# A change to a kernel

A Trainium2 kernel in raw Bass. Each change is traced through the code before it is run; then its result is given, and at the end why.

## The inputs

From the reference program:

~~~python
D_MODEL = 1024
BATCH = 1
SEQ = 512
DEPTH = 2
GRID_W = 64
CTX_LEN = 256
HEAD_DIM = 64
D_MIX = D_MODEL
W_SC = D_MIX // 4
W_CF = D_MIX // 4
W_GA = D_MIX // 4
W_WA = D_MIX - W_SC - W_CF - W_GA
N_HEADS_GA = W_GA // HEAD_DIM
N_KV_GA = N_HEADS_GA // 2
N_HEADS_WA = W_WA // HEAD_DIM
N_KV_WA = N_HEADS_WA // 2
SC_WIDTH = 3
CF_WIDTH = 31
WINDOW = 128
BLOCK = 128
ROPE_THETA = 10000.0
N_GROUPS = 4
N_PER_GROUP = 8
N_EXPERTS = N_GROUPS * N_PER_GROUP
TOP_K = 2
D_EXPERT = D_MODEL // 2
MOE_BLOCK = 128
NORM_EPS = 1e-6
NEG = -1e30
PROJ_SIZES = (W_SC, W_SC, W_SC, 2 * W_CF,
              W_GA, N_KV_GA * HEAD_DIM, N_KV_GA * HEAD_DIM,
              W_WA, N_KV_WA * HEAD_DIM, N_KV_WA * HEAD_DIM)
D_IN = sum(PROJ_SIZES)
kernel_name = 'hybrid_head_group_flow_block'
_drawn_inputs = setup_inputs
def setup_inputs(seed: int = 0) -> dict:
    key = jax.random.key(seed)
    ks = iter(jax.random.split(key, 27))
    L, D = DEPTH, D_MODEL
    def nrm(shape, scale):
        return jax.random.normal(next(ks), shape, jnp.float32) * scale
    def gain(shape):
        return 1.0 + nrm(shape, 0.05)
    return {
        'x': nrm((BATCH, SEQ, D), 1.0),
        'c': nrm((BATCH, D), 1.0),
        'ctx': nrm((BATCH, CTX_LEN, D), 1.0),
        'c_ctx': nrm((D,), 1.0),
        'mod_w': nrm((L, D, 6 * D), 0.5 * D ** -0.5),
        'mod_b': nrm((L, 6 * D), 0.02),
        'norm1_g': gain((L, D)),
        'norm2_g': gain((L, D)),
        'w_in': nrm((L, D, D_IN), D ** -0.5),
        'conv_a_w': nrm((L, SC_WIDTH, W_SC), SC_WIDTH ** -0.5),
        'conv_b_w': nrm((L, CF_WIDTH, W_CF), CF_WIDTH ** -0.5),
        'conv_b_b': nrm((L, W_CF), 0.02),
        'ln_b_g': gain((L, W_CF)),
        'ln_b_b': nrm((L, W_CF), 0.02),
        'qn_c_g': gain((L, HEAD_DIM)),
        'kn_c_g': gain((L, HEAD_DIM)),
        'qn_d_g': gain((L, HEAD_DIM)),
        'kn_d_g': gain((L, HEAD_DIM)),
        'sink_d': nrm((L, N_HEADS_WA), 0.5),
        'w_out': nrm((L, D_MIX, D), D_MIX ** -0.5),
        'rg_w': nrm((L, D, N_GROUPS), D ** -0.5),
        'rg_b': nrm((L, N_GROUPS), 0.01),
        're_w': nrm((L, D, N_EXPERTS), D ** -0.5),
        're_b': nrm((L, N_EXPERTS), 0.01),
        'e_gate': nrm((L, N_EXPERTS, D, D_EXPERT), D ** -0.5),
        'e_up': nrm((L, N_EXPERTS, D, D_EXPERT), D ** -0.5),
        'e_down': nrm((L, N_EXPERTS, D_EXPERT, D), D_EXPERT ** -0.5),
    }
def setup_inputs(seed=0):
    import zlib
    import numpy as np
    out = dict(_drawn_inputs(seed))
    spreads = {}
    factors = {'ctx': 2.824,
     'conv_b_b': 7.803,
     'ln_b_g': 5.269,
     'ln_b_b': 8.0,
     'qn_c_g': 8.0,
     'kn_c_g': 8.0,
     'qn_d_g': 8.0,
     'kn_d_g': 8.0,
     'sink_d': 8.0,
     'rg_b': 52.759,
     're_b': 6.211}
    for name, (base, spread) in spreads.items():
        noise = np.random.default_rng([zlib.crc32(name.encode()), seed]).standard_normal(out[name].shape)
        drawn = base * np.exp(spread * noise) if base else spread * noise
        out[name] = __import__('jax').numpy.asarray(drawn.astype(out[name].dtype))
    for name, factor in factors.items():
        out[name] = (out[name] * factor).astype(out[name].dtype)
    return out
~~~

## The kernel

This version passes the check below. Parts that the changes do not touch are left out, as marked.

~~~python
from contextlib import ExitStack
import concourse.bass as bass
from concourse import mybir
F32 = mybir.dt.float32
I32 = mybir.dt.int32
U32 = mybir.dt.uint32
ACT = mybir.ActivationFunctionType
ALU = mybir.AluOpType
AX = mybir.AxisListType
P = 128
D = 1024
KD = D // P
S = 512
C = 256
DEPTH = 2
XT, CT = S // P, C // P
NT = XT + CT
TOK = S + C
HD = 64
SCALE = HD ** -0.5
W_SC, W_CF, TAPS_A, TAPS_B = 256, 256, 3, 31
NG, NPG = 4, 8
NE = NG * NPG
DE = 512
B = 64
# ... lines 26 to 51 left out
def steps_before_attention(layer):
# ... lines 53 to 56 left out
    mod = [("mod", n) for n in range(12 * DEPTH)]
    steps, mod = mod[:MOD_FIRST], mod[MOD_FIRST:]
    for n, step in enumerate(conv + qkv):
        beside = 2 if n == 9 else 0 if n in (14, 15, 21) else 1
        steps += [step, *mod[:beside]]
        mod = mod[beside:]
    return steps
MOD_FIRST = 4
# ... lines 65 to 76 left out
        if chunk_of(layer, step) not in chunks:
# ... lines 78 to 82 left out
def hybrid_flow_block(nc, x, ctx_tokens, conditions, consts, smalls, rows, w_mod, w_in, w_out, w_router,
                      e_gate, e_up, e_down, out):
    stack = ExitStack()
    with stack:
# ... lines 87 to 90 left out
        def sems(name):
            return [sem(f"{name}{layer}") for layer in range(DEPTH)]
        h2_dram = [nc.dram_tensor(f"h2_dram{l}", ((TOK, S)[l] * 2, D // 2), F32, kind="Internal").ap() for l in range(DEPTH)]
        y_dram = [nc.dram_tensor(f"y_dram{l}", ((2 * (TOK, S)[l] + B) * 2, D // 2), F32, kind="Internal").ap() for l in range(DEPTH)]
        ring = sb("ring", [P, SLOTS, SLOT])
        xres = sb("xres", [P, NT, D])
        r1 = sb("r1", [P, 6144])
        r2 = sb("r2", [P, 6144])
        r3 = sb("r3", [P, 6144])
        const = sb("const", [P, N_CONST])
        small = sb("small", [P, DEPTH, N_SMALL])
        row = sb("row", [P, DEPTH, N_ROW])
        cond = sb("cond", [P, KD, 32])
        mod_row = sb("mod_row", [P, 512])
        mod = sb("mod", [P, DEPTH, 6 * KD, 2])
        amp = sb("amp", [P, 2, KD])
        ssq = sb("ssq", [P, NT])
        rstd = sb("rstd", [P, NT])
        qk_sum = sb("qk_sum", [P, 8])
        qk_std = sb("qk_std", [P, 8])
        qk_rstd = sb("qk_rstd", [P, 8])
        inverse = mod_row[:, 0:2 * P].rearrange("p (b n) -> p b n", b=2)
        inv_rows = mod_row[:, 2 * P:3 * P]
# ... lines 114 to 120 stand in the diff
        h2T = r1[:, 0:2048].rearrange("p (b k t) -> p b k t", b=2, k=KD)
        h2_tok = r1[:, 2048:4096].rearrange("p (b n) -> p b n", b=2)
        scratch = r1[:, 4096:5120].rearrange("p (b n) -> p b n", b=2)
        catT = r2[:, :].rearrange("p (k t) -> p k t", k=8)
        glu_w = 15 + S + 15 + C + 15
        glu = r2[:, 3072:3072 + 2 * glu_w].rearrange("p (i t) -> p i t", i=2)
        square = r2[:, 3072:3072 + 1536].rearrange("p (i t) -> p i t", i=2)
        qk = r2[:, 4704:5088]
        qk_tmp = r2[:, 5088:5472]
        ln_std = r2[:, 3072:3072 + TOK]
        xg = r2[:, 0:512]
        xgT = r2[:, 1024:1536].rearrange("p (j h t) -> p j h t", j=4, h=2)
        silu = r2[:, 1536:1792]
        hid = r2[:, 1792:2048]
        hidT = r2[:, 2048:2304].rearrange("p (j h t) -> p j h t", j=2, h=2)
        y_rows = r2[:, 2560:3072]
        xn = r3[:, :].rearrange("p (i n) -> p i n", i=NT)
        v_tok = r3[:, 0:1536].rearrange("p (i n) -> p i n", i=NT)
        qT = r3[:, 1536:4608].rearrange("p (i t) -> p i t", i=4)
        kT = r3[:, 4608:6144].rearrange("p (i t) -> p i t", i=2)
        cx_w = 1 + S + 1 + C + 1
        cx = r3[:, 1536:1536 + 2 * cx_w].rearrange("p (i t) -> p i t", i=2)
        conv_a = r3[:, 4608:6144].rearrange("p (i t) -> p i t", i=2)
# ... lines 144 to 152 stand in the diff
                n *= d
            v = r3[:, first:first + n]
            if len(dims) == 2:
                v = v.rearrange("p (a b) -> p a b", a=dims[0])
            if len(dims) == 3:
                v = v.rearrange("p (a b c) -> p a b c", a=dims[0], b=dims[1])
            return v
# ... lines 160 to 165 left out
        ident, ones = cst("ident"), cst("ones")
# ... lines 167 to 172 left out
        ps = stack.enter_context(nc.psum_tensor("ps", [P, 8, 512], F32))
        ps_flat = ps[:, :, :].rearrange("p b n -> p (b n)")
        consts_in = sem("consts_in")
        x_in = sem("x_in")
        first_half, second_half = sem("first_half"), sem("second_half")
        vec = sem("vector_step")
        act_step = sem("scalar_step")
        cond_ready = sem("cond_ready")
        mod_psum = sems("mod_psum")
# ... lines 182 to 188 stand in the diff
        qk_scaled, qk_ready, qkT_psum, qkT_ready = sems("qk_scaled"), sems("qk_ready"), sems("qkT_psum"), sems("qkT_ready")
        conv_done, ln_psum, ln_centred, ln_sq = sems("conv_done"), sems("ln_psum"), sems("ln_centred"), sems("ln_sq")
        ln_stds, ln_done = sems("ln_stds"), sems("ln_done")
        s_psum, neg_max, exp_done, sink_exp = sems("s_psum"), sems("neg_max"), sems("exp_done"), sems("sink_exp")
        pT_psum, pT_ready, o_psum, o_ready = sems("pT_psum"), sems("pT_ready"), sems("o_psum"), sems("o_ready")
        keys_zeroed, keys_padded = sems("keys_zeroed"), sems("keys_padded")
        inv_ready = sems("inv_ready")
        amp_ready, bc_psum, bc_ready = sems("amp_ready"), sems("bc_psum"), sems("bc_ready")
        out_psum, out_read, x_mid = sems("out_psum"), sems("out_read"), sems("x_mid")
        h2_ready, h2_stored = sems("h2_ready"), sems("h2_stored")
        h2T_psum, h2T_ready, logit_psum = sems("h2T_psum"), sems("h2T_ready"), sems("logit_psum")
        router_in = sem("router_in")
        route_exp, route_ask = sems("route_exp"), sems("route_ask")
        chosen, rank_psum, onehots, list_psum, route_done = (sems("chosen"), sems("rank_psum"), sems("onehots"),
                                                             sems("list_psum"), sems("route_done"))
        idx_copied, gathered, scattered = sems("idx_copied"), sems("gathered"), sems("scattered")
        gate_psum, up_psum, silu_ready, hid_ready = sems("gate_psum"), sems("up_psum"), sems("silu_ready"), sems("hid_ready")
        xgT_psum, xgT_ready, hidT_psum, hidT_ready = sems("xgT_psum"), sems("xgT_ready"), sems("hidT_psum"), sems("hidT_ready")
        y_psum, y_ready = sems("y_psum"), sems("y_ready")
        y_loaded = [sem(f"y_loaded_tile{i}_") for i in range(NT)]
        y_scaled, y_weighted, x_done = sems("y_scaled"), sems("y_weighted"), sems("x_done")
        out_stored = sem("out_stored")
        def tiles_of(layer):
            return NT if layer == 0 else XT
        def streams_of(layer):
            return [(0, 0, S), (1, S, C)][:2 if layer == 0 else 1]
        def key_tiles(layer, group, i):
            if i >= XT:
# ... lines 217 to 239 left out
        def turned_bank(n):
            return 7 if n < MOD_CONV else 1
        def slot_ap(n, width=512):
            return ring[:, n % SLOTS, 0:8 * width].rearrange("p (k n) -> p k n", k=8)
# ... lines 244 to 323 left out
        def _(pe):
# ... lines 325 to 327 left out
            def mod_sums(n):
                wait_chunk(chunk_index(0, ("mod", n)))
                if n >= 2:
                    pe.wait_ge(mod_rows, n - 1 if n <= MOD_CONV else n)
                w = slot_ap(chunk_index(0, ("mod", n)))
                for k in range(2):
                    for g in range(4):
                        mm = pe.matmul(ps[32 * g:32 * g + 32, mod_bank(n), :], cond[:, 2 * g + k, :], w[:, 2 * g + k, :],
                                       start=(k == 0), stop=(k == 1), tile_position=(0, 32 * g))
                mm.then_inc(mod_psum[n // 12], 1)
            def mod_turn(n):
                pe.wait_ge(mod_rows, n + 1)
                for t in range(4):
                    at = 8 * n + 2 * t
                    mm = pe.matmul(ps[:, turned_bank(n), at:at + 2], mod_row[:, t * P:(t + 1) * P], cst("select"),
# ... lines 343 to 364 stand in the diff
                    pe.wait_ge(conv_act[layer], at - 1)
                w = slot_ap(n, width)
                col = ct * P - first
# ... lines 368 to 374 stand in the diff
                pe.wait_ge(qk_ready[layer], u + 1)
                if u >= 2:
                    pe.wait_ge(qkT_ready[layer], u - 1)
                elif layer == 0:
                    pe.wait_ge(mod_rows, MOD_CONV)
                    pe.wait_ge(mod_ready, 3)
                for r in range(2 if is_full(layer, i) else 0):
                    pe.transpose(ps[:, 6 + u % 2, r * P:(r + 1) * P], qk[:, r * P:(r + 1) * P], ident)
                pe.transpose(ps[:, 6 + u % 2, 2 * P:3 * P], qk[:, 256:384], ident).then_inc(qkT_psum[layer], 1)
            def qkv_projection(layer, u):
                i = u % NT
                n = chunk_index(layer, ("qkv", u))
                if i == 0:
                    wait_chunk(n)
                if u >= 2:
                    pe.wait_ge(qk_scaled[layer], u - 1)
                elif layer == 0 and u == 1:
# ... lines 392 to 398 stand in the diff
                    qk_transposes(layer, u - 1)
            def ln_sums(layer, which):
                if which == 0:
                    pe.wait_ge(conv_done[layer], 2 * len(streams_of(layer)))
                    src = catT[:, 2:4, :]
                else:
                    pe.wait_ge(ln_sq[layer], 2)
                    src = square
                for j, t0, tn in streams_of(layer):
                    for i in range(2):
                        mm = pe.matmul(ps[:, 2 + j, 0:tn], ones, src[:, i, t0:t0 + tn], start=(i == 0), stop=(i == 1))
                mm.then_inc(ln_psum[layer], 1)
            def scores(layer, u, unit):
# ... lines 412 to 420 left out
                if w:
# ... lines 422 to 424 left out
                    if group == 1 and i < XT - 1:
# ... lines 426 to 429 left out
                pe.matmul(ps[:, bank + 1, 0:C], q, kT_pad[:, group, kv, S:TOK], start=True, stop=True).then_inc(s_psum[layer], 1)
            def attend(layer, u, unit, last_pT):
                i, group, kv, r = unit
                a, b = key_tiles(layer, group, i)
                tiles = list(range(a, b)) + list(range(XT, NT))
# ... lines 435 to 438 left out
                for n in range(len(tiles)):
                    at = 512 - w + n * P
                    mm = pe.transpose(ps_flat[:, 2048 + at:2048 + at + P], prob[:, u % 2, at:at + P], ident)
                mm.then_inc(pT_psum[layer], 1)
            def weigh(layer, pair, unit):
                i, group, kv, _ = unit
                a, b = key_tiles(layer, group, i)
                tiles = list(range(a, b)) + list(range(XT, NT))
# ... lines 447 to 450 left out
                for n, t in enumerate(tiles):
                    at = 512 - w + n * P
                    for r in range(2):
                        mm = pe.matmul(ps[r * HD:(r + 1) * HD, 6 + pair % 2, 0:P],
# ... lines 455 to 458 left out
                pe.transpose(ps[:, 6 + pair % 2, P:2 * P], inverse[:, pair % 2, :], ident).then_inc(o_psum[layer], 1)
# ... lines 460 to 477 left out
            def broadcast(layer, b):
                _, column, _, j = bc_list(layer)[b]
                if column is None:
                    pe.wait_ge(amp_ready[layer], 4)
                if b >= 2:
                    pe.wait_ge(bc_ready[layer], b - 1)
                for k in range(KD):
                    value = amp[:, j, k:k + 1] if column is None else mod[:, layer, column + k, j:j + 1]
                    mm = pe.transpose(ps_flat[:, bc_bank(b) * 512 + k * P:bc_bank(b) * 512 + (k + 1) * P],
                                      value.to_broadcast([P, P]), ident)
                mm.then_inc(bc_psum[layer], 1)
            def h2_transposes(layer, i):
# ... lines 490 to 492 left out
                for k in range(KD):
                    mm = pe.transpose(ps_flat[:, 2048 + k * P:2048 + (k + 1) * P], h2_tok[:, i % 2, k * P:(k + 1) * P], ident)
                mm.then_inc(h2T_psum[layer], 1)
            def logits(layer, i):
# ... lines 497 to 499 left out
                for k in range(KD):
                    mm = pe.matmul(ps[:, 6, i * 36:(i + 1) * 36], h2T[:, i % 2, k, :], router_w[:, k, :],
                                   start=(k == 0), stop=(k == KD - 1))
                mm.then_inc(logit_psum[layer], 1)
            def out_projection(layer):
# ... lines 505 to 510 left out
                for u in range(2 * tiles):
# ... lines 512 to 522 left out
                    mm.then_inc(out_psum[layer], 1)
# ... lines 524 to 535 left out
            def ranks(layer):
# ... lines 537 to 539 left out
                pe.matmul(ps[:, 0, 0:tiles * NE], cst("before"), picked[:, 0:tiles, :], start=True, stop=False)
# ... lines 541 to 544 left out
                mm.then_inc(rank_psum[layer], 1)
            def lists(layer):
# ... lines 547 to 551 left out
                mm.then_inc(list_psum[layer], 1)
            def experts(layer):
                def in_transposes():
                    for j in range(4):
                        mm = pe.transpose(ps[:, 4, j * P:(j + 1) * P], xg[:, j * P:(j + 1) * P], ident)
                    mm.then_inc(xgT_psum[layer], 1)
                def side_by_side(bank, width, x, w, k, last):
                    for g in range(2):
                        mm = pe.matmul(ps[g * B:(g + 1) * B, bank, 0:width], x, w[:, k, g * width:(g + 1) * width],
# ... lines 561 to 564 left out
                with pe.Fori(0, NE // 2) as pair:
                    for odd in range(2):
# ... lines 567 to 570 left out
                        with pe.Fori(first, end) as q:
                            pe.wait_ge(xgT_ready[layer], q + 1)
                            pe.wait_ge(first_half, loaded(n) + PAIR * pair)
                            for k in range(KD):
                                if k == KD // 2:
                                    pe.wait_ge(second_half, loaded(n) + PAIR * pair)
                                mm = side_by_side(0, DE // 2, xgT[:, k % 4, k // 4, :], gate, k, KD - 1)
                            mm.then_inc(gate_psum[layer], 1)
                            pe.wait_ge(first_half, loaded(n + 1) + PAIR * pair)
                            for k in range(KD):
                                if k == KD // 2:
                                    pe.wait_ge(second_half, loaded(n + 1) + PAIR * pair)
                                mm = side_by_side(1, DE // 2, xgT[:, k % 4, k // 4, :], up, k, KD - 1)
                            mm.then_inc(up_psum[layer], 1)
# ... lines 585 to 587 left out
                            for j in range(2):
                                mm = pe.transpose(ps[:, 2, j * P:(j + 1) * P], hid[:, j * P:(j + 1) * P], ident)
                            mm.then_inc(hidT_psum[layer], 1)
# ... lines 591 to 593 left out
                            for k in range(4):
                                if k == 2:
                                    pe.wait_ge(second_half, loaded(n + 2) + PAIR * pair)
                                mm = side_by_side(3, D // 2, hidT[:, k % 2, k // 2, :], down, k, 3)
                            mm.then_inc(y_psum[layer], 1)
            pe.wait_ge(consts_in, 80)
            pe.wait_ge(cond_ready, 1)
            for layer in range(DEPTH):
# ... lines 602 to 625 left out
                if layer == 0:
                    pe.wait_ge(mod_ready, 4)
# ... lines 628 to 638 left out
        def _(ve):
            steps = [0]
            def own(ins):
                steps[0] += 1
                ins.then_inc(vec, 1)
            def settle(back=0):
                ve.wait_ge(vec, steps[0] - back)
            def amplitude(layer, name, column, before):
                for j in range(2):
                    ins = nc.vector.scalar_tensor_tensor(out=amp[:, j, :], in0=mod[:, layer, column:column + KD, j],
                                                         scalar=1.0, in1=sml(layer, name), op0=ALU.add, op1=ALU.mult)
                    ins.then_inc(amp_ready[layer], 1)
                ve.wait_ge(amp_ready[layer], before + 2)
            def mod_copy(layer, first, end, n, turned):
                ve.wait_ge(mod_turned, turned)
                bias = sml(layer, "mod_b")[:, 4 * first:4 * end].unsqueeze(2).to_broadcast([P, 4 * (end - first), 2])
                at = 8 * (12 * layer + first)
# ... lines 656 to 673 stand in the diff
                        ins = nc.vector.memset(pads[0][:, :, at:at + pads[2]], 0.0)
                ins.then_inc(pads_ready[layer], 1)
                ve.wait_ge(pads_ready[layer], 1)
            def conv_a_group(layer):
                w = sml(layer, "conv_a")
                for i in range(2):
                    ve.wait_ge(conv_act[layer], CONV_ACT[2 + i])
                    ve.wait_ge(conv_psum[layer], CONV_AT[4 + i] + 1)
                    for j, t0, tn in streams_of(layer):
                        at = t0 + 1 + j
                        ins = nc.vector.tensor_tensor(cx[:, i, at:at + tn], cx[:, i, at:at + tn],
                                                      ps[:, (i % 2) * 2 + j, 0:tn], ALU.mult)
                    ins.then_inc(conv_mul[layer], 1)
                for i in range(2):
                    ve.wait_ge(conv_mul[layer], i + 1)
                    for tap in range(TAPS_A):
                        for j, t0, tn in streams_of(layer):
                            src = cx[:, i, t0 + j + tap:t0 + j + tap + tn]
                            dst = conv_a[:, i, t0:t0 + tn]
                            wt = w[:, i * TAPS_A + tap:i * TAPS_A + tap + 1]
                            if tap == 0:
                                own(nc.vector.tensor_scalar(dst, src, wt, None, ALU.mult))
                            else:
                                own(nc.vector.scalar_tensor_tensor(out=dst, in0=src, scalar=wt, in1=dst,
                                                                   op0=ALU.mult, op1=ALU.add))
                        settle()
                    for j, t0, tn in streams_of(layer):
                        own(nc.vector.tensor_tensor(catT[:, i, t0:t0 + tn], catT[:, i, t0:t0 + tn],
                                                    conv_a[:, i, t0:t0 + tn], ALU.mult))
            def glu_product(layer):
                for i in range(2):
                    ve.wait_ge(conv_act[layer], CONV_ACT[8 + i])
                    for j, t0, tn in streams_of(layer):
                        at = t0 + 15 * (1 + j)
# ... lines 708 to 710 left out
            def conv_b_tap(layer, tap):
                w = sml(layer, "conv_b")
                ns = len(streams_of(layer))
                for i in range(2):
                    if tap:
                        settle(0 if tap == TAPS_B - 1 else ns)
                    for j, t0, tn in streams_of(layer):
# ... lines 718 to 724 left out
                        ins = nc.vector.scalar_tensor_tensor(out=dst, in0=src, scalar=wt, in1=dst,
                                                             op0=ALU.mult, op1=ALU.add)
                        if tap == TAPS_B - 1:
                            ins.then_inc(conv_done[layer], 1)
                        else:
                            own(ins)
            def rotate(layer, u):
                group, i = divmod(u, NT)
                full = is_full(layer, i)
                c0 = 0 if full else 256
# ... lines 735 to 738 left out
                nc.vector.tensor_reduce(qk_sum[:, h0:6], qk_tmp[:, c0:384].rearrange("p (h d) -> p h d", d=HD),
                                        AX.X, ALU.add).then_inc(qk_sums[layer], 1)
# ... lines 741 to 752 left out
                nc.vector.tensor_tensor(heads[:, nh - 2:nh, :], bank[:, nh - 2:nh, :],
                                        qk_rstd[:, 4:6].unsqueeze(2).to_broadcast([P, 2, HD]),
                                        ALU.mult).then_inc(qk_scaled[layer], 1)
# ... lines 756 to 760 left out
                ins = nc.vector.tensor_tensor(heads[:, nh - 2:nh, :], heads[:, nh - 2:nh, :],
                                              gains[:, HD:2 * HD].unsqueeze(1).to_broadcast([P, 2, HD]), ALU.mult)
                if i >= XT:
                    ins.then_inc(qk_ready[layer], 1)
# ... lines 765 to 778 left out
                nc.vector.tensor_tensor(qk[:, :], qk[:, :], qk_tmp[:, :], ALU.add).then_inc(qk_ready[layer], 1)
# ... lines 780 to 786 left out
            def ln_centre(layer):
                ve.wait_ge(ln_psum[layer], 1)
                for i in range(2):
                    for j, t0, tn in streams_of(layer):
                        ins = nc.vector.scalar_tensor_tensor(out=catT[:, 2 + i, t0:t0 + tn], in0=ps[:, 2 + j, 0:tn],
                                                             scalar=-1.0 / W_CF, in1=catT[:, 2 + i, t0:t0 + tn],
                                                             op0=ALU.mult, op1=ALU.add)
                ins.then_inc(ln_centred[layer], 1)
            def ln_scale(layer):
# ... lines 796 to 799 left out
                for i in range(2):
                    nc.vector.tensor_tensor(catT[:, 2 + i, 0:n], catT[:, 2 + i, 0:n], ln_std[:, 0:n],
                                            ALU.mult).then_inc(ln_centred[layer], 1)
            def unit_max(layer, u, unit):
# ... lines 804 to 810 left out
                if group == 0:
                    ins = nc.vector.tensor_scalar(stat[:, u % 4, 0:1], stat[:, u % 4, 3:4], -SCALE, None, ALU.mult)
                else:
                    h = 2 * kv + r
                    ins = nc.vector.tensor_scalar(stat[:, u % 4, 0:1], stat[:, u % 4, 3:4], -SCALE,
                                                  nsink[:, layer, h:h + 1], ALU.mult, ALU.min)
                ins.then_inc(neg_max[layer], 1)
# ... lines 818 to 828 left out
            def pair_out(layer, pair, unit):
# ... lines 830 to 833 left out
                nc.vector.tensor_tensor(catT[:, 4 + 2 * group + kv, i * P:(i + 1) * P], ps[:, 6 + pair % 2, 0:P],
                                        inv_rows[:, :], ALU.mult).then_inc(o_ready[layer], 1)
# ... lines 836 to 846 left out
            def residual(layer, u):
                tiles = tiles_of(layer)
                c, i = divmod(u, tiles)
                j = 0 if i < XT else 1
                ve.wait_ge(out_psum[layer], u + 1)
                if u == 0:
                    ve.wait_ge(bc_ready[layer], bc_before(layer, "sh2"))
                cols = slice(c * 512, (c + 1) * 512)
                if u >= 2:
                    ve.wait_ge(x_mid[layer], u - 1)
                nc.vector.tensor_tensor(scratch[:, u % 2, :], ps[:, u % 2, :], g1_b[:, j, cols], ALU.mult).then_inc(out_read[layer], 1)
                ve.wait_ge(out_read[layer], u + 1)
# ... lines 859 to 865 stand in the diff
                settle()
                if i >= 2:
                    ve.wait_ge(h2T_psum[layer], i - 1)
                    ve.wait_ge(h2_stored[layer], 16 * (i - 1))
                own(nc.vector.scalar_tensor_tensor(out=h2_tok[:, i % 2, :], in0=xres[:, i, :], scalar=rstd[:, i:i + 1],
                                                   in1=amp2_b[:, j, :], op0=ALU.mult, op1=ALU.mult))
                settle()
                nc.vector.tensor_tensor(h2_tok[:, i % 2, :], h2_tok[:, i % 2, :], sh2_b[:, j, :],
                                        ALU.add).then_inc(h2_ready[layer], 1)
            def route(layer):
# ... lines 876 to 941 left out
                nc.vector.tensor_tensor(picked, one[0], one[1], ALU.add).then_inc(chosen[layer], 1)
# ... lines 943 to 990 left out
                for a in range(2 * t):
                    c, i = divmod(a, t)
                    own(nc.vector.tensor_scalar(hot_r[:, a, :], cst("slot"), dest_r[:, c, i:i + 1], None, ALU.is_equal))
                    nc.vector.tensor_scalar(hot_q[:, a, :], cst("slot")[:, 0:B], dest_q[:, c, i:i + 1], value[:, c, i:i + 1],
                                            ALU.is_equal, ALU.mult).then_inc(onehots[layer], 1)
# ... lines 996 to 1014 left out
                nc.vector.tensor_scalar(list_scatter[:, 0:MAXB + 1], empty[:, 0:MAXB + 1], 2.0, half, ALU.mult,
                                        ALU.add).then_inc(route_done[layer], 1)
                settle()
            def experts(layer):
# ... lines 1019 to 1024 left out
                with ve.Fori(0, blocks) as q:
                    ve.wait_ge(silu_ready[layer], q + 1)
                    ve.wait_ge(up_psum[layer], q + 1)
                    nc.vector.tensor_tensor(hid, silu, ps[:, 1, 0:256], ALU.mult).then_inc(hid_ready[layer], 1)
# ... lines 1029 to 1033 left out
            def combine(layer, i):
                j = 0 if i < XT else 1
                y = y_pair[i]
                ve.wait_ge(y_loaded[i], 16 * (layer + 1))
                ve.wait_ge(y_scaled[layer], i + 1)
                own(nc.vector.scalar_tensor_tensor(out=y[:, 0, :], in0=y[:, 1, :], scalar=gates[:, 1, i:i + 1],
                                                   in1=y[:, 0, :], op0=ALU.mult, op1=ALU.add))
                settle()
                nc.vector.tensor_tensor(y[:, 0, :], y[:, 0, :], g2_b[:, j, :], ALU.mult).then_inc(y_weighted[layer], 1)
# ... lines 1043 to 1058 stand in the diff
                    conv_b_tap(layer, tap)
                conv_a_group(layer)
                if layer == 0:
                    mod_copy(0, MOD_FIRST, 12, turned_bank(MOD_FIRST), MOD_CONV)
                    mod_copy(1, 0, MOD_CONV - 12, turned_bank(MOD_FIRST), MOD_CONV)
                for u in range(QKV_UNITS):
                    if layer == 0 and u == QKV_UNITS - 1:
                        mod_copy(1, MOD_CONV - 12, 12, turned_bank(MOD_CONV), 24)
# ... lines 1067 to 1074 left out
                amplitude(layer, "norm2", 4 * KD, 2)
                attention(layer)
                tiles = tiles_of(layer)
                for u in range(2 * tiles):
                    if u > tiles:
                        norm2(layer, u - tiles - 1)
                    residual(layer, u)
# ... lines 1082 to 1089 stand in the diff
            def own(ins):
                steps[0] += 1
                ins.then_inc(act_step, 1)
# ... lines 1093 to 1121 stand in the diff
                    ac.wait_ge(mod_turned, n)
                nc.scalar.copy(mod_row[:, :], ps[:, mod_bank(n), :]).then_inc(mod_rows, 1)
            def conv_copies(layer, tiles):
                for ct in tiles:
                    ac.wait_ge(conv_psum[layer], CONV_AT[ct] + 1)
                    if ct == 6:
                        ac.wait_ge(pads_ready[layer], 1)
                    i = ct % 2
                    for j, t0, tn in streams_of(layer):
                        src = ps[:, i * 2 + j, 0:tn]
                        if ct < 2:
                            ins = nc.scalar.copy(catT[:, i, t0:t0 + tn], src)
                        elif ct < 4:
                            ins = nc.scalar.copy(cx[:, i, t0 + 1 + j:t0 + 1 + j + tn], src)
                        elif ct < 8:
                            ins = nc.scalar.copy(glu[:, i, t0 + 15 * (1 + j):t0 + 15 * (1 + j) + tn], src)
                        else:
                            ins = nc.scalar.activation(catT[:, 2 + i, t0:t0 + tn], src, ACT.Sigmoid)
                    ins.then_inc(conv_act[layer], 1)
            def qkv_copies(layer, u):
                group, i = divmod(u, NT)
                full = is_full(layer, i)
                c0 = 0 if full else 256
# ... lines 1145 to 1151 left out
                nc.scalar.activation(qk_tmp[:, c0:384], ps[:, 4 + u % 2, c0:384], ACT.Square).then_inc(qk_square[layer], 1)
                ac.wait_ge(qk_sums[layer], u + 1)
                nc.scalar.activation(qk_std[:, h0:6], qk_sum[:, h0:6], ACT.Sqrt, bias=eps,
                                     scale=1.0 / HD).then_inc(qk_stds[layer], 1)
            def ln_squares(layer):
                n = S + (C if layer == 0 else 0)
                ac.wait_ge(ln_centred[layer], 1)
                for i in range(2):
                    nc.scalar.activation(square[:, i, 0:n], catT[:, 2 + i, 0:n], ACT.Square).then_inc(ln_sq[layer], 1)
            def ln_roots(layer):
                n = S + (C if layer == 0 else 0)
                ac.wait_ge(ln_psum[layer], 2)
                nc.scalar.activation(ln_std[:, 0:n], ps_flat[:, 1024:1024 + n], ACT.Sqrt, bias=eps,
                                     scale=1.0 / W_CF).then_inc(ln_stds[layer], 1)
            def ln_silu(layer):
                n = S + (C if layer == 0 else 0)
                for i in range(2):
                    ac.wait_ge(ln_centred[layer], i + 2)
                    nc.scalar.activation(catT[:, 2 + i, 0:n], catT[:, 2 + i, 0:n], ACT.Silu,
                                         bias=sml(layer, "ln_b")[:, i:i + 1],
                                         scale=sml(layer, "ln_g")[:, i:i + 1]).then_inc(ln_done[layer], 1)
            def unit_exp(layer, u, unit):
# ... lines 1174 to 1182 left out
                nc.scalar.activation(prob[:, u % 2, 512 - w:TOK], ps_flat[:, base + 512 - w:base + TOK], ACT.Exp,
                                     bias=stat[:, u % 4, 0:1], scale=SCALE,
                                     accum_out=stat[:, u % 4, 1:2]).then_inc(exp_done[layer], 1)
                if group == 1:
                    h = 2 * kv + r
                    nc.scalar.activation(stat[:, u % 4, 2:3], row[:, layer, 4 * HD + h:4 * HD + h + 1], ACT.Exp,
                                         bias=stat[:, u % 4, 0:1]).then_inc(sink_exp[layer], 1)
            def unit_pT(layer, u, unit):
# ... lines 1191 to 1196 left out
                nc.scalar.copy(probT[:, u % 2, 512 - w:TOK], ps_flat[:, 2048 + 512 - w:2048 + TOK]).then_inc(pT_ready[layer], 1)
# ... lines 1198 to 1215 left out
            def store_broadcasts(layer, first, end):
                for b in range(first, end):
                    _, _, dst, j = bc_list(layer)[b]
                    ac.wait_ge(bc_psum[layer], b + 1)
                    at = bc_bank(b) * 512
                    if dst is g2_b:
                        ac.wait_ge(logit_psum[layer], tiles_of(layer))
                    nc.scalar.copy(dst[:, j, :], ps_flat[:, at:at + 1024]).then_inc(bc_ready[layer], 1)
            def norm2(layer, i):
                tiles = tiles_of(layer)
                ac.wait_ge(x_mid[layer], tiles + i + 1)
# ... lines 1227 to 1231 left out
                nc.scalar.activation(rstd[:, i:i + 1], ssq[:, i:i + 1], ACT.Sqrt, bias=eps, scale=1.0 / D).then_inc(rms_std[layer], 1)
            def store_h2T(layer, i):
# ... lines 1234 to 1236 left out
                nc.scalar.copy(h2T[:, i % 2, :, :].rearrange("p k t -> p (k t)"), ps_flat[:, 2048:3072]).then_inc(h2T_ready[layer], 1)
            def experts(layer):
                ac.wait_ge(route_done[layer], 1)
                blocks = ac.value_load(blk_table[0:1, NE:NE + 1], min_val=1, max_val=MAXB)
                nc.scalar.copy(silu[:, 0:1], ssq[:, 0:1]).then_inc(y_ready[layer], 1)
# ... lines 1242 to 1254 left out
                    ac.wait_ge(scattered[layer], 16 * q)
                    rows_out()
            def combine(layer, i):
                y = y_pair[i][:, 0, :]
                ac.wait_ge(y_loaded[i], 16 * (layer + 1))
                nc.scalar.activation(y, y, ACT.Copy, scale=gates[:, 0, i:i + 1]).then_inc(y_scaled[layer], 1)
# ... lines 1261 to 1274 stand in the diff
                    if kind == "qkv":
                        qkv_copies(layer, n)
                        if n == LN_MEAN + 1:
                            ln_squares(layer)
                        if n == LN_VAR:
                            ln_roots(layer)
# ... lines 1281 to 1284 left out
                tiles = tiles_of(layer)
                for i in range(tiles):
# ... lines 1287 to 1289 left out
                store_h2T(layer, tiles - 1)
                store_broadcasts(layer, bc_before(layer, "g2"), len(bc_list(layer)))
                ac.wait_ge(route_ask[layer], 1)
                nc.scalar.activation(part(1092, NT, NG + 1)[:, 0:tiles, :], part(1062, NT, NG + 1)[:, 0:tiles, :],
                                     ACT.Exp).then_inc(route_exp[layer], 1)
                experts(layer)
                if layer == DEPTH - 1:
                    for i in range(tiles):
                        combine(layer, i)
        @block.gpsimd
        def _(po):
            count = po.alloc_register("count")
            count_in = po.alloc_register("count_in")
            po.dma_start(xres[:, 0:XT, :], x.rearrange("o (i p) n -> p (o i) n", p=P)).then_inc(x_in, 16)
            po.dma_start(xres[:, XT:NT, :], ctx_tokens.rearrange("o (i p) n -> p (o i) n", p=P)).then_inc(x_in, 16)
            for layer in range(DEPTH):
                tiles = tiles_of(layer)
# ... lines 1307 to 1360 left out
                for i in range(tiles):
                    po.wait_ge(y_weighted[layer], i + 1)
                    nc.gpsimd.tensor_tensor(xres[:, i, :], xres[:, i, :], y_pair[i][:, 0, :], ALU.add).then_inc(x_done[layer], 1)
                    if layer == DEPTH - 1:
                        po.wait_ge(x_done[layer], i + 1)
                        po.dma_start(out[0, i * P:(i + 1) * P, :], xres[:, i, :]).then_inc(out_stored, 16)
            po.wait_ge(out_stored, 16 * XT)
# ... lines 1368 to 1384 left out
    ac = (token % GRID_W).astype(np.float32)[:, None] * inv
# ... lines 1386 to 1407 left out
    for layer in range(DEPTH):
# ... lines 1409 to 1434 left out
~~~

## The check

Each version is built for the chip and then run in the instruction-level simulator with its race detector on. The run must end, and the outputs must be finite and agree with the reference within bounds. A version can fail by a data race, a semaphore race, a deadlock, NaN or inf, wrong values, a read of memory that it has not written, or a refusal by the build. The simulator fills memory that was never written with NaN and refuses most reads of bytes that still belong to an earlier tile.

## Change 1, to the kernel above

~~~diff
--- before.py
+++ after.py
@@ -114,7 +114,7 @@
         stat = sb("stat", [P, 4, 4])
         nsink = sb("nsink", [P, DEPTH, 4])
         router_w = sb("router_w", [P, KD, NG + NE])
-        h1T = r1[:, :].rearrange("p (k t) -> p k t", k=KD)
+        h1T = r1[:, :].rearrange("p (i k t) -> p i k t", i=NT, k=KD)
         prob = r1[:, 0:1536].rearrange("p (b n) -> p b n", b=2)
         probT = r1[:, 1536:3072].rearrange("p (b n) -> p b n", b=2)
         kT_pad = r1[:, 3072:6144].rearrange("p (g kv t) -> p g kv t", g=2, kv=2)
@@ -144,9 +144,9 @@
         g1_b = r3[:, 0:2048].rearrange("p (j n) -> p j n", j=2)
         amp2_b = r3[:, 2048:4096].rearrange("p (j n) -> p j n", j=2)
         sh2_b = r3[:, 4096:6144].rearrange("p (j n) -> p j n", j=2)
-        g2_b = r1[:, 0:2048].rearrange("p (j n) -> p j n", j=2)
+        g2_b = r1[:, 4096:6144].rearrange("p (j n) -> p j n", j=2)
         y_pair = [v.rearrange("p (c n) -> p c n", c=2) for v in (
-            r1[:, 2048:4096], r1[:, 4096:6144], r2[:, 0:2048], r2[:, 2048:4096], r2[:, 4096:6144], r3[:, 4096:6144])]
+            r1[:, 0:2048], r1[:, 2048:4096], r2[:, 0:2048], r2[:, 2048:4096], r2[:, 4096:6144], r3[:, 4096:6144])]
         def part(first, *dims):
             n = 1
             for d in dims:
@@ -182,7 +182,7 @@
         mod_rows, mod_turned, mod_ready = sem("mod_rows"), sem("mod_turned"), sem("mod_ready")
         xn_ready = sems("xn_ready")
         rms_std = sems("rms_std")
-        h1_psum, h1_lat, h1_ctx = sems("h1_psum"), sems("h1_lat"), sems("h1_ctx")
+        h1_psum, h1_act, h1_vec = sems("h1_psum"), sems("h1_act"), sems("h1_vec")
         conv_psum, conv_act, conv_mul = sems("conv_psum"), sems("conv_act"), sems("conv_mul")
         pads_ready = sems("pads_ready")
         qkv_psum, qk_square, qk_sums, qk_stds = sems("qkv_psum"), sems("qk_square"), sems("qk_sums"), sems("qk_stds")
@@ -343,22 +343,22 @@
                                    start=True, stop=True)
                 mm.then_inc(mod_turned, 1)
             def h1_transposes(layer):
-                pe.wait_ge(xn_ready[layer], NT)
-                for k in range(KD):
-                    if k >= 2:
-                        pe.wait_ge(h1_lat[layer], k - 1)
-                        pe.wait_ge(h1_ctx[layer], k - 1)
-                    for i in range(NT):
-                        mm = pe.transpose(ps_flat[:, (k % 2) * 1024 + i * P:(k % 2) * 1024 + (i + 1) * P],
-                                          xn[:, i, k * P:(k + 1) * P], ident)
+                for i in range(NT):
+                    pe.wait_ge(xn_ready[layer], i + 1)
+                    if i >= 2:
+                        pe.wait_ge(h1_act[layer], i - 1)
+                        pe.wait_ge(h1_vec[layer], i - 1)
+                    for k in range(KD):
+                        at = i % 2 * 1024 + k * P
+                        mm = pe.transpose(ps_flat[:, at:at + P], xn[:, i, k * P:(k + 1) * P], ident)
                     mm.then_inc(h1_psum[layer], 1)
             def conv_projection(layer, ct):
                 _, _, first, width = chunk_of(layer, ("conv", ct))
                 n = chunk_index(layer, ("conv", ct))
                 at = CONV_AT[ct]
                 if at == 0:
-                    pe.wait_ge(h1_lat[layer], KD)
-                    pe.wait_ge(h1_ctx[layer], KD)
+                    pe.wait_ge(h1_act[layer], NT)
+                    pe.wait_ge(h1_vec[layer], NT)
                 if at % 4 == 0:
                     wait_chunk(n)
                 if at >= 2:
@@ -368,7 +368,7 @@
                 for j, t0, tn in streams_of(layer):
                     for k in range(KD):
                         mm = pe.matmul(ps[:, (ct % 2) * 2 + j, 0:tn], w[:, k, col:col + P],
-                                       h1T[:, k, t0:t0 + tn], start=(k == 0), stop=(k == KD - 1))
+                                       h1T[:, t0 // P:(t0 + tn) // P, k, :], start=(k == 0), stop=(k == KD - 1))
                 mm.then_inc(conv_psum[layer], 1)
             def qk_transposes(layer, u):
                 i = u % NT
@@ -392,7 +392,7 @@
                     pe.wait_ge(mod_rows, MOD_CONV)
                 c0 = 0 if is_full(layer, i) else 256
                 for k in range(KD):
-                    mm = pe.matmul(ps[:, 4 + u % 2, c0:512], h1T[:, k, i * P:(i + 1) * P], slot_ap(n)[:, k, c0:512],
+                    mm = pe.matmul(ps[:, 4 + u % 2, c0:512], h1T[:, i, k, :], slot_ap(n)[:, k, c0:512],
                                    start=(k == 0), stop=(k == KD - 1))
                 mm.then_inc(qkv_psum[layer], 1)
                 if u >= 1:
@@ -656,18 +656,41 @@
                 nc.vector.tensor_tensor(mod[:, layer, 4 * first:4 * end, :],
                                         ps[:, n, at:at + 8 * (end - first)].rearrange("p (t j) -> p t j", j=2), bias,
                                         ALU.add).then_inc(mod_ready, 1)
-            def scale_tokens(layer):
-                ve.wait_ge(rms_std[layer], 1)
-                own(nc.vector.reciprocal(rstd[:, :], rstd[:, :]))
-                settle()
-                for i in range(NT):
-                    nc.vector.tensor_scalar(xn[:, i, :], xres[:, i, :], rstd[:, i:i + 1], None,
-                                            ALU.mult).then_inc(xn_ready[layer], 1)
-            def h1_context(layer):
-                for k in range(KD):
-                    ve.wait_ge(h1_psum[layer], k + 1)
-                    nc.vector.tensor_scalar(h1T[:, k, S:TOK], ps[:, (k % 2) * 2 + 1, 0:C], amp[:, 1, k:k + 1],
-                                            mod[:, layer, k, 1:2], ALU.mult, ALU.add).then_inc(h1_ctx[layer], 1)
+            def scale_tokens(layer, i):
+                ve.wait_ge(rms_std[layer], i + 1)
+                own(nc.vector.reciprocal(rstd[:, i:i + 1], rstd[:, i:i + 1]))
+                settle()
+                nc.vector.tensor_scalar(xn[:, i, :], xres[:, i, :], rstd[:, i:i + 1], None,
+                                        ALU.mult).then_inc(xn_ready[layer], 1)
+            def modulate(layer, i):
+                ve.wait_ge(h1_psum[layer], i + 1)
+                j = 0 if i < XT else 1
+                for k in range(KD // 2, KD):
+                    at = i % 2 * 1024 + k * P
+                    ins = nc.vector.tensor_scalar(h1T[:, i, k, :], ps_flat[:, at:at + P], amp[:, j, k:k + 1],
+                                                  mod[:, layer, k, j:j + 1], ALU.mult, ALU.add)
+                ins.then_inc(h1_vec[layer], 1)
+            def tokens_in(layer):
+                if layer == 0:
+                    for i in range(NT):
+                        scale_tokens(layer, i)
+                    mod_copy(0, 0, MOD_FIRST, turned_bank(0), MOD_FIRST)
+                    ve.wait_ge(mod_ready, 1)
+                    amplitude(layer, "norm1", KD, 0)
+                    for i in range(NT):
+                        modulate(layer, i)
+                    return
+                ve.wait_ge(mod_ready, 4)
+                amplitude(layer, "norm1", KD, 0)
+                for n in range(NT + 3):
+                    if n < NT:
+                        combine(layer - 1, n)
+                    if n - 2 == 4:
+                        ve.wait_ge(x_done[layer - 1], NT)
+                    if 2 <= n < NT + 2:
+                        scale_tokens(layer, n - 2)
+                    if n >= 3:
+                        modulate(layer, n - 3)
             def clear_pads(layer):
                 for pads in ((cx, (0, 1 + S, 2 + S + C), 1), (glu, (0, 15 + S, 30 + S + C), 15)):
                     for at in pads[1]:
@@ -859,7 +882,7 @@
                 nc.vector.tensor_tensor(xres[:, i, cols], xres[:, i, cols], scratch[:, u % 2, :], ALU.add).then_inc(x_mid[layer], 1)
             def norm2(layer, i):
                 j = 0 if i < XT else 1
-                ve.wait_ge(rms_std[layer], i + 2)
+                ve.wait_ge(rms_std[layer], NT + i + 1)
                 if i == 0:
                     ve.wait_ge(bc_ready[layer], bc_before(layer, "g2"))
                 own(nc.vector.reciprocal(rstd[:, i:i + 1], rstd[:, i:i + 1]))
@@ -1043,16 +1066,7 @@
             ve.wait_ge(consts_in, 80)
             for layer in range(DEPTH):
                 own(nc.vector.tensor_scalar(nsink[:, layer, :], row[:, layer, 4 * HD:4 * HD + 4], -1.0, None, ALU.mult))
-                if layer == 0:
-                    scale_tokens(layer)
-                    mod_copy(0, 0, MOD_FIRST, turned_bank(0), MOD_FIRST)
-                    ve.wait_ge(mod_ready, 1)
-                    amplitude(layer, "norm1", KD, 0)
-                else:
-                    ve.wait_ge(mod_ready, 4)
-                    amplitude(layer, "norm1", KD, 0)
-                    scale_tokens(layer)
-                h1_context(layer)
+                tokens_in(layer)
                 clear_pads(layer)
                 glu_product(layer)
                 for tap in range(TAPS_EARLY):
@@ -1082,8 +1096,9 @@
                 norm2(layer, tiles - 1)
                 route(layer)
                 experts(layer)
-                for i in range(tiles):
-                    combine(layer, i)
+                if layer == DEPTH - 1:
+                    for i in range(tiles):
+                        combine(layer, i)
         @block.scalar
         def _(ac):
             steps = [0]
@@ -1093,29 +1108,40 @@
             def settle():
                 ac.wait_ge(act_step, steps[0])
             eps = cst("eps")
-            def rms_of_tokens(layer):
-                for i in range(NT):
-                    if layer == 0:
-                        if i == 0:
-                            ac.wait_ge(x_in, 32)
-                    else:
-                        if i + 1 < NT:
-                            if i == 0:
-                                combine(layer - 1, 0)
-                            combine(layer - 1, i + 1)
-                        ac.wait_ge(x_done[layer - 1], i + 1)
-                        if i == 4:
-                            settle()
-                    own(nc.scalar.activation(xn[:, i % 4 if layer else i, :], xres[:, i, :], ACT.Square, accum_out=ssq[:, i:i + 1]))
-                settle()
-                nc.scalar.activation(rstd[:, :], ssq[:, :], ACT.Sqrt, bias=eps, scale=1.0 / D).then_inc(rms_std[layer], 1)
-            def h1_latents(layer):
-                for k in range(KD):
-                    ac.wait_ge(h1_psum[layer], k + 1)
-                    if k == 0:
-                        ac.wait_ge(amp_ready[layer], 2)
-                    nc.scalar.activation(h1T[:, k, 0:S], ps[:, (k % 2) * 2, :], ACT.Identity, bias=mod[:, layer, k, 0:1],
-                                         scale=amp[:, 0, k:k + 1]).then_inc(h1_lat[layer], 1)
+            def rms_of_tokens(layer, i):
+                if layer == 0:
+                    if i == 0:
+                        ac.wait_ge(x_in, 32)
+                    squares = xn[:, i, :]
+                else:
+                    ac.wait_ge(x_done[layer - 1], i + 1)
+                    squares = y_pair[i][:, 1, :]
+                own(nc.scalar.activation(squares, xres[:, i, :], ACT.Square, accum_out=ssq[:, i:i + 1]))
+                settle()
+                nc.scalar.activation(rstd[:, i:i + 1], ssq[:, i:i + 1], ACT.Sqrt, bias=eps,
+                                     scale=1.0 / D).then_inc(rms_std[layer], 1)
+            def modulate(layer, i):
+                ac.wait_ge(h1_psum[layer], i + 1)
+                j = 0 if i < XT else 1
+                if i == 0:
+                    ac.wait_ge(amp_ready[layer], 2)
+                for k in range(KD // 2):
+                    at = i % 2 * 1024 + k * P
+                    ins = nc.scalar.activation(h1T[:, i, k, :], ps_flat[:, at:at + P], ACT.Identity,
+                                               bias=mod[:, layer, k, j:j + 1], scale=amp[:, j, k:k + 1])
+                ins.then_inc(h1_act[layer], 1)
+            def tokens_in(layer):
+                if layer == 0:
+                    for i in range(NT):
+                        rms_of_tokens(layer, i)
+                    return
+                for n in range(NT + 3):
+                    if n < NT:
+                        combine(layer - 1, n)
+                    if 2 <= n < NT + 2:
+                        rms_of_tokens(layer, n - 2)
+                    if n >= 3:
+                        modulate(layer, n - 3)
             def mod_sums(n):
                 ac.wait_ge(mod_psum[n // 12], n % 12 + 1)
                 if n >= 1:
@@ -1261,14 +1287,15 @@
             ac.wait_ge(consts_in, 80)
             nc.scalar.activation(cond[:, :, :], cond[:, :, :], ACT.Silu).then_inc(cond_ready, 1)
             for layer in range(DEPTH):
-                rms_of_tokens(layer)
-                started = False
+                tokens_in(layer)
+                started = layer > 0
                 for kind, n in steps_before_attention(layer):
                     if kind == "mod":
                         mod_sums(n)
                         continue
                     if not started:
-                        h1_latents(layer)
+                        for i in range(NT):
+                            modulate(layer, i)
                         started = True
                     if kind == "conv" and n in CONV_ACT:
                         conv_copies(layer, [n])
~~~

### Trace

1. Diff in order.
 - `h1T`: same 6144 columns of r1, now (i k t), so tile i is r1[1024i : 1024i+1024].
 - `g2_b`: r1[0:2048] to r1[4096:6144]. `y_pair[0]` and `[1]` become r1[0:2048] and r1[2048:4096].
 - Semaphores `h1_lat`, `h1_ctx` become `h1_act`, `h1_vec`.
 - `h1_transposes`: token-tile loop over bank pairs 0-1 and 2-3; `conv_projection` waits and moving operand; `qkv_projection` stationary operand.
 - Vector: `scale_tokens(i)`, `modulate`, `tokens_in`; the `norm2` threshold on `rms_std`; trailing `combine` only in the last layer.
 - Scalar: per-tile `rms_of_tokens`, `modulate`, `tokens_in`, `started = layer > 0`.

2. Operand shapes. `h1T[:, t0 // P:(t0 + tn) // P, k, :]` is [128,4,128] for the latents (tiles 0:4) and [128,2,128] for the context (4:6), with strides 1024 and 1. Output is 512 or 256 fp32 columns, one bank at most. Is a 3-D moving operand against a 2-D output accepted? `pe.matmul(ps[:, 0, 0:tiles * NE], cst("before"), picked[:, 0:tiles, :]...)` has the same form, and the element counts match. Token order is 128i + t, as before. `h1T[:, i, k, :]` is a contiguous [128,128] stationary block.

3. PSUM during transposes. Tile i puts k=0..3 in bank 2(i%2) and k=4..7 in bank 2(i%2)+1. Scalar reads `range(KD // 2)`, the even bank; Vector reads `range(KD // 2, KD)`, the odd bank. Can the two readers collide? They read different banks of a tile; on different tiles, even against odd never coincide either. PE at i=2 rewrites banks 0-1 after `h1_act >= 1` and `h1_vec >= 1`; at i=5 it needs 4 of each, so tile 3 is drained. One increment follows four reads per engine; the Trainium skill's PSUM page calls the ScalarE and VectorE queues strict FIFO, and the increment is on the last engine instruction. Conv takes banks 0-3 after both reach NT=6.

4. Layer 0 run. Scalar does all six squares, each followed by `settle()` and a Sqrt that raises `rms_std`. Vector waits i+1, takes the reciprocal of column i, settles, then overwrites xn[i], whose square dump finished before that Sqrt. Six `xn_ready` feed PE. Vector then does `mod_copy` (bank 7), waits `mod_ready` 1, and computes amplitude with its own wait to 2. Scalar runs its four `mod_sums`, which need nothing from `modulate`, then at i=0 waits `amp_ready` 2. That also orders its reads of `mod`, columns 0..3 with j=0 or 1, since Vector had waited for the copy.

5. Layer 1 schedule by hand.
 - Scalar n=0,1: combine 0,1. n=2: combine 2, rms 0. n=3: combine 3, rms 1, modulate 0. n=6: rms 4, modulate 3. n=7: rms 5, modulate 4. n=8: modulate 5.
 - Vector has the same skeleton, with an extra `x_done >= 6` at n=6.
 - Is there a cycle? Vector combine 2 needs `y_scaled` 3, which Scalar issues before blocking on rms 0. Rms 0 needs `x_done` 1, from Pool after `y_weighted` 1, which Vector raised at n=0. Vector scale 0 needs `rms_std` 1; PE needs `xn_ready` 1; both modulate(0) calls need `h1_psum` 1. At n=6, `x_done` 6 needs `y_weighted` 6, issued at n=5. Each wait is fed by earlier work.

6. New overlap in r1. h1T tile 0 is y_pair[0][:,0], last read by Pool's add. Does modulate(0) follow it? Rms 0 waits `x_done >= 1`, then `rms_std`, `xn_ready`, `h1_psum`: ordered for both engines. Tile 1 is y_pair[0][:,1], read by Vector's combine (settled before `y_weighted`) and reused for Scalar's square dump, which is settled before `rms_std` 1; tile 1 is written after `h1_psum` 2. Tiles 2 and 3 are the two halves of y_pair[1]; `x_done` 2 precedes `rms_std` 2. Tiles 4 and 5 are g2_b, read through combine 5. Transpose 4 needs `xn_ready` 5, issued only after Vector's `x_done >= NT`, hence after all `y_weighted`.

7. New overlap in r3. xn tiles 4 and 5 are y_pair[5]. Tile 4 is written at n=6; could Pool still be reading y_pair[5][:,0]? `if n - 2 == 4: ve.wait_ge(x_done[layer - 1], NT)` closes it. Tile 5 also receives the square dump of rms 5; the scale waits for `rms_std` 6, after the settle.

8. Could xn tiles 0..3, written during later combines, erase `gates`? Its declaration is left out. The removed square dump already wrote r3[0:4096] at i=0..3, before `combine(layer - 1, 5)` read gates, and old y_pair and g2_b together covered r1, r2 and r3[4096:6144]. Gates must therefore lie outside all three regions. The new union is the same.

9. g2_b now covers scratch, r1[4096:5120]. Its copy follows `store_h2T(layer, tiles - 1)` and waits `logit_psum` for all tiles; those logits depend on the last norm2, which Scalar begins only after `x_mid` reaches 2*tiles, the final scratch read. Are y_pair[0] and [1] loaded over live h2T or h2_tok? The load waits are in left-out lines; the loads consume expert results, which come after routing, hence after every logit. Storage of h2_tok must precede the experts' gathers from h2_dram.

10. amp is rewritten in layer 1 before the combines instead of after. Might PE still be broadcasting the old amp? Vector's first norm2 in layer 0 waits `bc_ready` for everything before g2, which includes the amp2 broadcasts its own `amp2_b` read requires. Hence those transposes are done.

11. Counts. `rms_std` receives 6 in `tokens_in` and one per norm2: first threshold 7, last 12 in layer 0 and 10 in layer 1. Final combines run on both engines in layer 1 only; layer 0's are in `tokens_in` of layer 1. Six in layer 0 match Pool's six adds.

12. Removed waits. `h1_context` ended at `h1_psum` 8 before `clear_pads` overwrote the cx pads in r3[1536:3078]; now modulate(5) waits `h1_psum` 6, all xn reads. The glu pads in r2[3072:4698] overlap y_pair[3] and [4], covered by `x_done` 6, and the square dumps are ordered by `rms_std` 6. Scalar's catT copies over y_pair[2] come after `x_done` 6 as well. Whether a left-out line still names `h1_lat` or `h1_ctx` cannot be seen; every printed use is replaced.

13. Weighing: no printed access is left unordered and no wait lacks its increment. The riskiest new access is the write of xn[4] over y_pair[5], closed by `ve.wait_ge(x_done[layer - 1], NT)`; next is h1T over y_pair and g2_b, closed by the x_done, rms_std, xn_ready, h1_psum chain. The forecast is a pass, with residual risk in the left-out lines around g2_b's new place.

Verdict before the run: it passes the check (chance of passing: 87 in 100).

### Result

The version passed the check.

## Why change 1 passed

A near version failed with a data race:

~~~text
RaceCondition: Single-core race (core 0)
WRITE(r3) without proper synchronization with prior op READ(r3) which is Pool instruction #184, but this WRITE is only synchronized with Pool instructions through #183.
Prior Instruction I-7524 :  PL TensorTensor wait:S[y_weighted0]>=6 out=[dt.float32@xres_set+5120:[[6144, 128], [1, 1024]]] in=[dt.float32@xres_set+5120:[[6144, 128], [1, 1024]], dt.float32@r3_set+4096:[[6144, 128], [1, 1024]]] op=AluOpType.add  update:S[x_done0]++1
[cut]
~~~

From that version to this one:

~~~diff
--- before.py
+++ after.py
@@ -686,4 +686,6 @@
                     if n < NT:
                         combine(layer - 1, n)
+                    if n - 2 == 4:
+                        ve.wait_ge(x_done[layer - 1], NT)
                     if 2 <= n < NT + 2:
                         scale_tokens(layer, n - 2)
~~~

The place where this could most easily have broken is `scale_tokens(layer, 4)` in layer 1. It writes xn tile 4, which is r3 columns 4096 to 5119, and those columns are also `y_pair[5][:, 0, :]`. Pool reads them in its last add, `xres[:, i, :] + y_pair[i][:, 0, :]` with i = 5.

Without the extra wait, Vector passes `ve.wait_ge(rms_std[layer], i + 1)` at 5. Scalar raised that value after `x_done` reached 5, which covers Pool's adds for tiles 0 to 4 only. The near version's message shows this gap. The prior read is a Pool TensorTensor on `xres_set+5120` (tile 5) and `r3_set+4096`, waiting for `y_weighted0` >= 6, and the write is ordered only through Pool #183, while the read is #184. The message does not name the writing instruction; it is likely the tile 4 scaling, since the two versions differ only before that call.

`if n - 2 == 4: ve.wait_ge(x_done[layer - 1], NT)` holds the write until all six adds have completed. It cannot block for ever, because both engines issue `combine` for tile 5 at n = 5. The rule comes from the code and the message: a write into reused columns needs a wait that covers the last reader on another engine.

The trace in hindsight. Step 7 decided it: it names tile 4 over `y_pair[5][:,0]`, Pool's read and the closing `x_done` wait, and step 13 ranks that access first. The recount agrees: `rms_std` thresholds 7 to 12 in layer 0 and up to 10 in layer 1, cx columns ending at 3078, glu at 4698. Steps 8, 9 and 10 inferred the place of `gates`, the order of the y loads and the list of broadcasts, whose own lines are left out, and step 12 left open whether an unseen line names `h1_lat` or `h1_ctx`. The pass settles these for the build and the simulator only; the chip was not run.

To carry over. When a whole-buffer phase is turned into a per-tile pipeline over shared columns, map each tile's write to the other view that holds those columns and check that its wait counts that view's last reader, whose tile number may be higher than the writer's own.
